# Adaptive-norm transformer block: four token mixers, gated merge, gated feed-forward network

A Trainium2 kernel in raw Bass, and a series of changes to it. Each change is traced through the code, then its result is given.

The kernel streams weight pieces from DRAM through the four slots of `RAW`; ACT copies each into `HI`, DVE subtracts to form `LO`, and PE multiplies with both halves to approach full fp32 precision. The opening phase runs four quarters: SP issues the `START` list of 64 modulation pieces and 8 key pieces, PE sums the modulation rows, and ACT and DVE turn them into the scale and shift of the normalised tokens in `H`. Modulation pieces, which are not split, cycle through seven buffers, two of which are `RAW` slots 2 and 3, while key pieces alternate between `RAW` slots 0 and 1. Afterwards window, gate, branch, output and feed-forward pieces pass through all four slots. Counting semaphores order the work, among them `landed` and `keys_landed` for arrivals, `hi_done` and `lo_done` for the split, `used` for the matmuls, and `mod1_used` for the modulation buffers.

## The inputs

The reference program's inputs, by name, type and shape:

~~~text
x: float32 [1, 256, 2048]
c: float32 [1, 2048]
ctx: float32 [1, 256, 2048]
c_ctx: float32 [2048]
w_mod: float32 [1, 2048, 12288]
b_mod: float32 [1, 12288]
g_mix: float32 [1, 2048]
g_ffn: float32 [1, 2048]
g_final: float32 [2048]
w_in: float32 [1, 2048, 4096]
w_pool: float32 [1, 4, 128, 128]
pool_scale: float32 [1, 512]
gmlp_ln_g: float32 [1, 512]
w_sp: float32 [1, 4, 128, 128]
b_sp: float32 [1, 4, 128]
conv_w: float32 [1, 4, 512]
conv_b: float32 [1, 512]
w_rg: float32 [1, 2, 4, 128, 128]
b_rg: float32 [1, 2, 512]
w_ig: float32 [1, 2, 4, 128, 128]
b_ig: float32 [1, 2, 512]
lru_lam: float32 [1, 2, 512]
rpb: float32 [1, 4, 15, 31]
w_branch: float32 [1, 4, 512, 2048]
w_gate: float32 [1, 2048, 4, 2048]
w_out: float32 [1, 2048, 2048]
w_ffn_gate: float32 [1, 2048, 5632]
w_ffn_up: float32 [1, 2048, 5632]
w_ffn_down: float32 [1, 5632, 2048]
~~~

## The kernel

This version passes the check below. Parts that the changes do not touch are left out, as marked.

~~~python
from contextlib import ExitStack
import numpy as np
import concourse.bass as bass
from concourse import mybir
F32 = mybir.dt.float32
F32R = mybir.dt.float32r
ALU = mybir.AluOpType
ACT = mybir.ActivationFunctionType
AX_X = mybir.AxisListType.X
P = 128
D = 2048
T = 256
KT = D // P
BW = 512
G4 = BW // P
NB = 4
DFF = 5632
FC = DFF // BW
RING = 4
PC = 2 * BW
GRID = 64
WIN_R, WIN_C = 8, 16
POOL_WINDOWS = (2, 4, 8, 16)
PAD = 8
ZW = T + 2 * PAD
CONV = 4
LW = T + CONV
EPS = 1e-6
MASKED = -1e30
NDR = 7
PITCH = 128
START = []
for _q in range(4):
    for _j in range(16):
        if _j in (9, 13):
            START.append(("keys", _q, _j // 13))
        START.append(("mod", _q, _j))
MOD_RING = 7
WIN0 = 0
MIX0 = WIN0 + 8 * 8
BLK = NB * 8 + NB * 2
OUT0 = MIX0 + 4 * BLK
FFN0 = OUT0 + 4 * 8
LOOP0 = FFN0 + 16
PRE0 = LOOP0 + (FC - 2) * 24
LAST0 = PRE0 + 24
ENDING = [(FC - 2, 0), (FC - 2, 1), (FC - 1, 0), (FC - 1, 1), (FC - 2, 2), (FC - 1, 2), (FC - 2, 3), (FC - 1, 3)]
S_POOL, S_U, S_V, S_LRU, S_LG, S_Q, S_K, S_VAL = range(8)
WIN_ORDER = (S_K, S_VAL, S_Q, S_LRU, S_POOL, S_V, S_U, S_LG)
PA_BMOD, PA_GMIX, PA_GFFN = 0, 96, 112
PB_PS, PB_CW, PB_CB, PB_BR, PB_BI, PB_LAM = 0, 4, 20, 24, 32, 40
PB_N = 48
CST_MASK, CST_N = 128, 192
ATT_A, ATT_B = 32, 49
POOL_AT = (58, 60, 62, 64)
SMALL_MM = 67
MOD2_0, EARLY, MOD_TILES = 24, 3, 3 * KT
MOD_AT = [[t for t in range(MOD_TILES) if 2 + t * (BLK - 2) // MOD_TILES == w] for w in range(BLK)]
LRU_AT = (71, 77, 83, 88)
class Own:
    def __init__(self, eng, sem):
        self.eng, self.sem, self.n, self.i, self.per = eng, sem, 0, None, 0
    def did(self, ins):
        ins.then_inc(self.sem, 1)
        self.n += 1
        return ins
    def wait(self, back=0):
        n = self.n - back
        self.eng.wait_ge(self.sem, n if self.i is None else n + self.i * self.per)
    def enter(self, i, first, per):
        self.i, self.per, self.n0 = i, per, self.n
        self.n -= first * per
    def leave(self, first, count):
        assert self.n + first * self.per - self.n0 == self.per, (self.n + first * self.per - self.n0, self.per)
        self.i = None
        self.n = self.n0 + count * self.per
def build(nc, x, c, ctx, c_ctx, w_mod, b_mod, g_mix, g_ffn, g_final, w_in, w_pool, pool_scale,
# ... lines 78 to 80 left out
    with ctxs:
        def sb(name, shape, dt=F32):
            return ctxs.enter_context(nc.sbuf_tensor(name, shape, dt))
        def sem(name):
            return ctxs.enter_context(nc.semaphore(name))
        RAW = sb("RAW", [P, RING, PC])
        HI = sb("HI", [P, RING, PC], F32R)
        LO = sb("LO", [P, RING, PC], F32R)
        H = sb("H", [P, 2, KT, 2, T], F32R)
        HX = H[:, 1, :, :, :]
        Y = H[:, 0, :, :, :]
        HID = H[:, 0, 0:G4, :, :]
        HIDL = H[:, 0, G4:2 * G4, :, :]
        SCF = sb("SCF", [P, 2, KT])
        CST = sb("CST", [P, CST_N])
        IDENT = CST[:, 0:P]
        PA = sb("PA", [P, P])
        PB = sb("PB", [P, PB_N])
# ... lines 99 to 102 left out
        EPSC = sb("EPSC", [P, 1])
        ST = sb("ST", [P, 64])
        LRC = sb("LRC", [P, 8, 8])
        MR = sb("MR", [P, 2, BW])
        ACCM = sb("ACCM", [P, 2, BW])
        ATT = sb("ATT", [P, 8704])
        XT = ATT[:, 0:8192].rearrange("p (s k t) -> p s k t", s=2, k=KT)
        PAROW = ATT[:, 8192:8320]
        PBROW = ATT[0:PB_N, 8320:8448]
        RP = ATT[0:NB * NDR, 8448:8576]
        KTT = ATT[:, 0:2048].rearrange("p (h t) -> p h t", h=G4)
        VAL = ATT[:, 2048:4096].rearrange("p (s n) -> p s n", s=4)
        QT = ATT[:, 4096:5120].rearrange("p (h t) -> p h t", h=G4)
        TB = ATT[:, 5120:6656].rearrange("p (h j n) -> p h j n", h=G4, j=6)
        PT = ATT[:, 6656:8704].rearrange("p (h j t) -> p h j t", h=2, j=4)
        S4 = ATT[:, 0:4096].rearrange("p (n e) -> p n e", n=NB)
        MG = ATT[:, 4096:8192].rearrange("p (f e) -> p f e", f=4)
        LT = ATT[:, 4096:8192].rearrange("p (u a e) -> p u a e", u=2, a=4)
        ACC = ATT[:, 0:4096].rearrange("p (n e) -> p n e", n=4)
        SG = ATT[:, 4096:5120]
        TG = ATT[:, 5120:6144]
        HD = ATT[:, 6144:7168]
        BR = sb("BR", [P, 12896])
        XTOK = BR[:, 0:8192].rearrange("p (s n) -> p s n", s=4)
        MROW = BR[:, 8192:9216]
        RAWX = BR[:, 9216:12288].rearrange("p (s e) -> p s e", s=3)
        CROW = BR[0:2 * KT, 8192:8320]
        SCP = BR[:, 12288:12800].rearrange("p (k n) -> p k n", k=KT)
        PICK = BR[:, 12800:12802]
        LP = BR[:, 0:2080].rearrange("p (g s w) -> p g s w", g=G4, s=2)
        LG = BR[:, 2080:3104]
        RC = BR[:, 2080:3104].rearrange("p (g t) -> p g t", g=G4)
        U = BR[:, 3104:4128].rearrange("p (g t) -> p g t", g=G4)
        V = BR[:, 4128:5152].rearrange("p (s n) -> p s n", s=2)
        ZP = BR[:, 5152:6240].rearrange("p (g w) -> p g w", g=G4)
        Z = BR[:, 6240:7264].rearrange("p (b e) -> p b e", b=2)
        YF = BR[:, 7264:8288].rearrange("p (g t) -> p g t", g=G4)
        PR = BR[:, 6240:8288].rearrange("p (u e) -> p u e", u=4)
        SW = BR[:, 8288:11360].rearrange("p (m n) -> p m n", m=24)
        WSPT = BR[:, 11360:11872].rearrange("p (g n) -> p g n", g=G4)
        LNG = BR[:, 11872:12384]
        BSP = BR[:, 12384:12896]
        HS = BR[:, 11360:11616]
        XM = BR[:, 0:4096].rearrange("p (s n) -> p s n", s=2)
        XMT = BR[:, 4096:8192].rearrange("p (k t) -> p k t", k=KT)
        DIAG = BR[:, 4096:6144].rearrange("p (k n) -> p k n", k=KT)
        ACCG = BR[:, 4096:6144].rearrange("p (m n) -> p m n", m=4)
        MR4 = BR[:, 8192:10240].rearrange("p (s e) -> p s e", s=4)
        ACCB = BR[:, 10368:11904].rearrange("p (s e) -> p s e", s=3)
        JUNK = ATT[:, 8192:8704]
        TMP = ATT[:, 7168:8192].rearrange("p (s n) -> p s n", s=2)
        DG = ATT[:, 7168:7424].rearrange("p (s n) -> p s n", s=2)
        GROW = (MR[:, 0, :], MR[:, 1, :], ACCM[:, 0, :], ACCM[:, 1, :])
        GROWS = (MR.rearrange("p s e -> p (s e)"), ACCM.rearrange("p s e -> p (s e)"))
        GFB = BR[:, 10368:12416]
        ONES = BR[:, 10240:10240 + P]
        OTOK = ATT[:, 0:4096].rearrange("p (n s e) -> p n s e", n=4, s=2)
        ps = ctxs.enter_context(nc.psum_tensor("ps", [P, 8, BW], F32))
        def pair(b):
            return ps[:, b:b + 2, :]
        def mod_raw(p):
            slot = p % MOD_RING
            extra = (MR.rearrange("p s e -> p (s e)"), ACCM.rearrange("p s e -> p (s e)"), RAW[:, 2, :], RAW[:, 3, :])
            return RAWX[:, slot, :] if slot < 3 else extra[slot - 3]
        def flat(ap):
            return ap.rearrange("p (b e) -> p b e", b=2)
        toeplitz = nc.dram_tensor("toeplitz_rows", [NB * NDR * GRID * PITCH], F32, kind="Internal").ap()
# ... lines 170 to 172 left out
        hi_done = sem("hi_done")
        lo_done = sem("lo_done")
        used = sem("piece_used")
        own_a, own_v = sem("act_own"), sem("dve_own")
        S = {}
        def s(name):
            if name not in S:
                S[name] = sem(name)
            return S[name]
        def view(w):
            return w.rearrange("(q t p) n -> p q t n", t=2, p=P)
        v_mod, v_in, v_out = view(w_mod[0]), view(w_in[0]), view(w_out[0])
        v_gate = w_gate[0].rearrange("(q t p) b n -> p q t (b n)", t=2, p=P)
        v_branch = w_branch[0].rearrange("b (q t p) n -> p (b q) t n", t=2, p=P)
        v_fg, v_fu, v_fd = view(w_ffn_gate[0]), view(w_ffn_up[0]), view(w_ffn_down[0])
        block = ctxs.enter_context(nc.Block())
        @block.sync
        def _(sp):
            def mod_piece(p, view, q, col):
                if p >= MOD_RING:
                    sp.wait_ge(s("mod1_used"), p - MOD_RING + 1)
                sp.dma_start(mod_raw(p).rearrange("p (t n) -> p t n", t=2),
                             view[:, q, :, col:col + BW]).then_inc(mod1_landed[p % MOD_RING], 16)
            def key_piece(p):
                if p >= 2:
                    sp.wait_ge(lo_done, p - 2 + 1 + 4)
                sp.dma_start(RAW[:, p % 2, :].rearrange("p (t n) -> p t n", t=2),
                             v_in[:, p, :, S_K * BW:(S_K + 1) * BW]).then_inc(keys_landed[p % 2], 16)
            def piece(p, j, view, q, col):
                sp.wait_ge(lo_done, p + 1)
                sp.dma_start(RAW[:, j % RING, :].rearrange("p (t n) -> p t n", t=2),
                             view[:, q, :, bass.ds(col, BW)]).then_inc(landed[j % RING], 16)
            sp.dma_start(CROW[0:KT, :], c[0].rearrange("(a n) -> a n", n=P)).then_inc(s("crow_in"), 16)
            sp.dma_start(CROW[KT:2 * KT, :], c_ctx.rearrange("(a n) -> a n", n=P)).then_inc(s("crow_in"), 16)
            sp.dma_start(CST[:, :], cst).then_inc(s("cst_in"), 16)
            tokens = (ctx[0, 0:P, :], ctx[0, P:T, :], x[0, 0:P, :], x[0, P:T, :])
            for k in range(4):
                sp.dma_start(XTOK[:, k, :], tokens[k]).then_inc(s(f"tokens{k}"), 16)
            for kind, q, j in START:
                if kind == "mod":
                    mod_piece(16 * q + j, v_mod, j % 8, (1 - j // 8) * D + q * BW)
                else:
                    key_piece(2 * q + j)
            for n, sl in enumerate(WIN_ORDER):
                if n == 0:
                    continue
                for j in range(8):
                    if n == 1 and j == 0:
                        sp.wait_ge(lo_done, 8 + 4)
                    if n == 1 and j in (2, 3):
                        sp.wait_ge(s("mod1_used"), 64)
                    piece(WIN0 + 8 * n + j, j, v_in, j, sl * BW)
            def gates(f, base):
                with sp.Fori(0, NB) as n:
                    for j in range(8):
                        piece(base + n * 8 + j, j, v_gate, j, n * D + f * BW)
            def branches(f, base):
                for j in range(8):
                    piece(base + 32 + j, j, v_branch, j, f * BW)
            with sp.Fori(0, 4) as f:
                gates(f, MIX0 + f * BLK)
                branches(f, MIX0 + f * BLK)
            with sp.Fori(0, 4) as n:
                for j in range(8):
                    piece(OUT0 + n * 8 + j, j, v_out, j, n * BW)
            for j in range(8):
                piece(FFN0 + j, j, v_fg, j, 0)
            for j in range(8):
                piece(FFN0 + 8 + j, j, v_fu, j, 0)
            with sp.Fori(1, FC - 1) as m:
                base = LOOP0 - 24 + m * 24
                for j in range(8):
                    piece(base + j, j, v_fg, j, m * BW)
                for j in range(8):
                    sp.wait_ge(lo_done, base + 8 + j + 1)
                    sp.dma_start(RAW[:, j % RING, :].rearrange("p (t n) -> p t n", t=2),
                                 v_fd[:, bass.ds(m * 2 - 2 + j % 2, 1), :, j // 2 * BW:j // 2 * BW + BW])\
                        .then_inc(landed[j % RING], 16)
                for j in range(8):
                    piece(base + 16 + j, j, v_fu, j, m * BW)
            for j in range(8):
                piece(PRE0 + j, j, v_fg, j, (FC - 1) * BW)
            for j in range(8):
                piece(PRE0 + 8 + j, j, v_fu, j, (FC - 1) * BW)
            for i, (m, n) in enumerate(ENDING):
                for j in range(2):
                    piece(PRE0 + 16 + 2 * i + j, 2 * i + j, v_fd, 2 * m + j, n * BW)
            for half in range(2):
                for t in range(2):
                    sp.wait_ge(s(f"rows_done{t}"), half + 1)
                    cols = slice(half * D // 2, (half + 1) * D // 2)
                    sp.dma_start(out[0, t * P:(t + 1) * P, cols].rearrange("p (n e) -> p n e", n=2),
                                 OTOK[:, 2 * half:2 * half + 2, t, :]).then_inc(s(f"stored{t}"), 16)
            for t in range(2):
                sp.wait_ge(s(f"stored{t}"), 32)
        @block.gpsimd
        def _(pool):
# ... lines 270 to 278 left out
]
# ... lines 280 to 304 left out
            def mod_group(g, slots, ring, landed):
                for k in range(KT):
                    pool.wait_ge(s("mod_used"), g * KT + (k + 3 - ring))
                    pool.dma_start(slots[:, k % ring, :], w_mod[0, k * P:(k + 1) * P, bass.ds(2 * D + g * BW, BW)])\
                        .then_inc(s(f"{landed}{k % ring}"), 16)
# ... lines 310 to 325 left out
        def _(act):
            own = Own(act, own_a)
            def key_high(p):
                act.wait_ge(keys_landed[p % 2], 16 * (p // 2 + 1))
                act.wait_ge(used, p + 1)
                act.activation(HI[:, p % RING, :], RAW[:, p % 2, :], ACT.Copy).then_inc(hi_done, 1)
            def high(base4, j):
                act.wait_ge(landed[j % RING], base4 * 16 + 16 * (j // 4 + 1 - 8 // RING))
                act.wait_ge(used, base4 * 4 + j + 1)
                act.activation(HI[:, j % RING, :], RAW[:, j % RING, :], ACT.Copy).then_inc(hi_done, 1)
            act.wait_ge(s("consts_set"), 1)
            act.wait_ge(s("c_turned"), 1)
            act.activation(ST[:, 16:48], ps[:, 6, 0:2 * KT], ACT.Sigmoid).then_inc(s("sigc"), 1)
            def input_context(q):
                act.wait_ge(s("mod1_read"), 2 * (q // 2) + 2)
                if q == 0:
                    act.wait_ge(s("xt_act"), 8)
                    act.wait_ge(s("xt_dve"), 8)
                for k in (2 * q, 2 * q + 1):
                    i = act.activation(XT[:, 0, k, :], XT[:, 0, k, :], ACT.Identity, scale=A1[:, k, 1:2], bias=MC1[:, k, 1:2])
                i.then_inc(s("hc_float"), 1)
            def input_high(q):
                act.wait_ge(s("hc_float"), q + 1)
                act.wait_ge(s("h_float"), q + 1)
                act.activation(H[:, :, 2 * q:2 * q + 2, 0, :], XT[:, :, 2 * q:2 * q + 2, :], ACT.Copy).then_inc(s("h_hi"), 1)
            for k in range(4):
                act.wait_ge(s(f"tokens{k}"), 16)
                act.activation(ATT[:, k * D:(k + 1) * D], XTOK[:, k, :], ACT.Square, accum_out=ST[:, k:k + 1])\
                    .then_inc(s("ssq"), 1)
            act.wait_ge(s("ssq"), 4)
            act.activation(ST[:, 4:8], ST[:, 0:4], ACT.Sqrt, bias=EPSC[:, 0:1], scale=1.0 / D).then_inc(s("rms"), 1)
            for b in range(0, 16, 2):
                act.wait_ge(s("x_turned"), b + 1)
                act.activation(XT[:, b // 8, b % 4 * 4:b % 4 * 4 + 4, b // 4 % 2 * P:b // 4 % 2 * P + P],
                               ps[:, b % 4, :].rearrange("p (k t) -> p k t", k=4), ACT.Copy).then_inc(s("xt_act"), 1)
            for q in range(4):
                for part in range(2):
                    act.wait_ge(s("mod1_used"), 16 * q + 8 * part + 8)
                    if q:
                        act.wait_ge(s("mod1_turned"), 2 * q - 1 + part)
                    act.activation(MROW[:, part * BW:(part + 1) * BW], ps[:, 4 + part, :], ACT.Copy).then_inc(s("mrow"), 1)
                    if part == 0:
                        for t in range(2):
                            key_high(2 * q + t)
                for t in range(2):
                    input_context(2 * q + t)
                    input_high(2 * q + t)
            def evac_win(n):
                act.wait_ge(used, WIN0 + 8 * n + 8 + 4)
                sl = WIN_ORDER[n]
                if sl in (S_K, S_VAL, S_Q) and n < 2:
                    act.wait_ge(s("h_lo"), 8)
                if sl == S_K:
                    i = act.activation(KTT, ps[:, 0:4, :], ACT.Copy)
                elif sl == S_VAL:
                    i = act.activation(VAL, ps[:, 4:8, :], ACT.Copy)
                elif sl == S_Q:
                    i = act.activation(flat(ATT[:, 4096:5120]), pair(0), ACT.Copy, scale=float(P) ** -0.5)
                elif sl == S_LRU:
                    for g in range(G4):
                        i = act.activation(LP[:, g, :, 2:2 + T], ps[:, 4 + g, :].rearrange("p (s t) -> p s t", s=2), ACT.Copy)
                elif sl == S_POOL:
                    for b in range(2):
                        i = act.activation(ZP[:, 2 * b:2 * b + 2, PAD:PAD + T],
                                           ps[:, b, :].rearrange("p (g t) -> p g t", g=2), ACT.Copy)
                elif sl == S_V:
                    i = act.activation(V, pair(2), ACT.Copy)
                elif sl == S_U:
                    i = act.activation(flat(BR[:, 3104:4128]), pair(0), ACT.Copy)
                else:
                    act.wait_ge(s("pooled"), 1)
                    i = act.activation(flat(LG), pair(2), ACT.Copy)
                i.then_inc(s("win_read"), 1)
            def gate(f, n, b):
                act.wait_ge(used, f * BLK + (MIX0 + 8 * n + 8 + 4))
                if not isinstance(f, int):
                    act.wait_ge(s("merge_add"), f * 4 + (n + 1 - 4))
                elif n == 0:
                    act.wait_ge(s("att_out"), 4)
                elif n == 3:
                    act.wait_ge(s("gelu_made"), 1)
                act.activation(flat(S4[:, n, :]), pair(b), ACT.Sigmoid).then_inc(s("gate_read"), 1)
            def straight(w):
                if w % 8 == 3 and 8 < w < 68:
                    evac_win(w // 8 - 1)
                if w == 18:
# ... lines 412 to 489 left out
            def merged_high(f):
                act.wait_ge(s("merge_add"), 4 * f + 4)
                act.wait_ge(used, MIX0 + 3 * BLK + 32 + 4)
                act.activation(HX[:, 4 * f:4 * f + 4, 0, :], MG[:, f, :].rearrange("p (k t) -> p k t", k=4), ACT.Copy)\
                    .then_inc(s("mg_hi"), 1)
            def gate1_rows(half):
                act.wait_ge(s("gate1_spread"), 1)
                act.activation(GROWS[half], pair(4 + 2 * half).rearrange("p b e -> p (b e)"), ACT.Copy).then_inc(s("gate1_rows"), 1)
# ... lines 498 to 504 left out
            def x_columns(n):
                act.wait_ge(s("xm_turned"), n + 1)
                act.activation(XMT[:, 4 * n:4 * n + 4, :].rearrange("p k t -> p (k t)"),
                               pair(4 + 2 * (n % 2)).rearrange("p b e -> p (b e)"), ACT.Copy).then_inc(s("xmt_set"), 1)
            merged_high(0)
            for n in range(4):
                for j in range(8):
# ... lines 512 to 515 left out
                    if w in (7, 8):
                        gate1_rows(w - 7)
                    if n and j == 6:
                        square(n - 1)
                    if n and j == 7:
                        x_columns(n - 1)
            high(FFN0 // 4, 0)
# ... lines 523 to 537 left out
            def ffn_gate(m, last):
                act.wait_ge(used, last + 1 + 4)
                if isinstance(m, int) and m == 0:
                    act.wait_ge(s("h2_lo"), 8)
                else:
                    act.wait_ge(s("ffn_gate_read"), m)
                act.activation(flat(SG), pair(0), ACT.Sigmoid).then_inc(s("ffn_sig"), 1)
            def hidden_high(m, hid=HID):
                act.wait_ge(s("hid_turned"), m + 1)
                act.activation(hid[:, :, 0, :], pair(2).rearrange("p b (k t) -> p (b k) t", k=2), ACT.Copy).then_inc(s("hid_hi"), 1)
# ... lines 548 to 582 left out
        def _(dve):
            own = Own(dve, own_v)
            tt, ts, stt = dve.tensor_tensor, dve.tensor_scalar, dve.scalar_tensor_tensor
            def key_low(p):
                dve.wait_ge(hi_done, p + 1)
                tt(LO[:, p % RING, :], RAW[:, p % 2, :], HI[:, p % RING, :], ALU.subtract).then_inc(lo_done, 1)
            def low(p, j):
                dve.wait_ge(hi_done, p + 1)
                tt(LO[:, j % RING, :], RAW[:, j % RING, :], HI[:, j % RING, :], ALU.subtract).then_inc(lo_done, 1)
            dve.memset(EPSC[:, :], EPS).then_inc(lo_done, 1)
            dve.memset(ST[:, 57:58], 0.0).then_inc(lo_done, 1)
            dve.memset(ST[:, 55:56], 0.0).then_inc(s("mod_used"), 1)
            dve.memset(ST[:, 56:57], 0.0).then_inc(s("mod_used"), 1)
            dve.memset(ST[:, 48:49], 0.0).then_inc(lo_done, 1)
            dve.memset(ST[:, 49:50], 0.0).then_inc(lo_done, 1)
            dve.memset(RP, 0.0).then_inc(s("rp_zero"), 1)
            own.did(dve.memset(SCP, 0.0)); own.wait()
            dve.wait_ge(s("cst_in"), 16)
            own.did(dve.reduce_sum(PICK, IDENT.rearrange("p (g j) -> p j g", g=4)[:, 0:2, :], AX_X)); own.wait()
            dve.wait_ge(lo_done, 4)
            dve.memset(ST[:, 50:51], 0.0).then_inc(s("consts_set"), 1)
            dve.wait_ge(s("sigc"), 1)
# ... lines 605 to 607 left out
            dve.tensor_copy(SCP[:, :, 0:2], SCF[:, :, :].rearrange("p w k -> p k w")).then_inc(s("sc_set"), 1)
            def mod1_columns(q, part):
                dve.wait_ge(s("mod1_turned"), 2 * q + part + 1)
                rows = ps[:, 7, 64 + 16 * q + 8 * part:72 + 16 * q + 8 * part].rearrange("p (k w) -> p k w", w=2)
                k0 = (1 - part) * KT + 4 * q
                bias = PA[:, PA_BMOD + k0:PA_BMOD + k0 + 4]
                tt(MC1[:, k0:k0 + 4, :], rows, bias.unsqueeze(2).to_broadcast([P, 4, 2]), ALU.add).then_inc(s("mod1_read"), 1)
                dve.wait_ge(s("mod1_read"), 2 * q + part + 1)
                if part == 0:
                    own.did(stt(A1[:, 4 * q:4 * q + 4, :], MC1[:, k0:k0 + 4, :], 1.0,
                                PA[:, PA_GMIX + 4 * q:PA_GMIX + 4 * q + 4].unsqueeze(2).to_broadcast([P, 4, 2]), ALU.add, ALU.mult))
                    own.wait()
            def input_float(q):
                if q == 0:
                    dve.wait_ge(s("xt_act"), 8)
                    dve.wait_ge(s("xt_dve"), 8)
                for k in (2 * q, 2 * q + 1):
                    i = ts(XT[:, 1, k, :], XT[:, 1, k, :], A1[:, k, 0:1], MC1[:, k, 0:1], ALU.mult, ALU.add)
                i.then_inc(s("h_float"), 1)
            def input_low(q):
                dve.wait_ge(s("h_hi"), q + 1)
                tt(H[:, :, 2 * q:2 * q + 2, 1, :], XT[:, :, 2 * q:2 * q + 2, :], H[:, :, 2 * q:2 * q + 2, 0, :],
                   ALU.subtract).then_inc(s("h_lo"), 1)
            dve.wait_ge(s("rms"), 1)
            own.did(dve.reciprocal(ST[:, 4:8], ST[:, 4:8])); own.wait()
            for k in range(4):
                ts(XTOK[:, k, :], XTOK[:, k, :], ST[:, 4 + k:5 + k], None, ALU.mult).then_inc(s("rows_scaled"), 1)
            for b in range(1, 16, 2):
                dve.wait_ge(s("x_turned"), b + 1)
                dve.tensor_copy(XT[:, b // 8, b % 4 * 4:b % 4 * 4 + 4, b // 4 % 2 * P:b // 4 % 2 * P + P],
                                ps[:, b % 4, :].rearrange("p (k t) -> p k t", k=4)).then_inc(s("xt_dve"), 1)
            dve.wait_ge(s("params_turned"), 1)
            own.did(dve.tensor_copy(PA[:, :], ps[:, 6, 0:P]))
            own.did(dve.tensor_copy(PB[:, :], ps[:, 7, 0:PB_N]))
            own.wait()
            dve.memset(ST[:, 51:52], 0.0).then_inc(s("params"), 1)
            for q in range(4):
                for part in range(2):
                    mod1_columns(q, part)
                    if part == 0:
                        for t in range(2):
                            key_low(2 * q + t)
                for t in range(2):
                    input_float(2 * q + t)
                for t in range(2):
                    input_low(2 * q + t)
            dve.memset(ST[:, 52:53], 0.0).then_inc(s("h_free"), 1)
            own.did(dve.memset(LP[:, :, :, 0:2], 0.0))
            own.did(dve.memset(LP[:, :, :, 2 + T:LW], 0.0))
            own.did(dve.memset(ZP[:, :, 0:PAD], 0.0))
            own.did(dve.memset(ZP[:, :, PAD + T:ZW], 0.0))
            def split_low(hi_sem, n, lo, src, hi_ap, done):
                dve.wait_ge(s(hi_sem), n)
                tt(lo, src, hi_ap, ALU.subtract).then_inc(s(done), 1)
            def mod_tile(g, k, acc):
                if isinstance(g, int) and g < EARLY:
                    src = MR[:, k % 2, :]
                    dve.wait_ge(s(f"mod_landed{k % 2}"), g * (KT // 2 * 16) + 16 * (k // 2 + 1))
                else:
                    src = MR4[:, k % 4, :]
                    dve.wait_ge(s(f"mod4_landed{k % 4}"), g * (KT // 4 * 16) + 16 * (k // 4 + 1 - EARLY * KT // 4))
                if k:
                    dve.wait_ge(s("mod_used"), g * KT + (k + 2))
                    i = stt(acc, src, SCF[:, 0, k:k + 1], acc, ALU.mult, ALU.add)
                else:
                    i = ts(acc, src, SCF[:, 0, k:k + 1], None, ALU.mult)
                i.then_inc(s("mod_used"), 1)
            def mod_columns(g, bank):
                dve.wait_ge(s("mod_turned"), g + 1)
                sums = MC2[:, bass.ds(g * 4, 4)]
                own.did(dve.reduce_sum(sums, ps[:, bank, :].rearrange("p (k n) -> p k n", k=4), AX_X))
                own.wait()
                tt(sums, sums, PA[:, bass.ds(g * 4 + 32, 4)], ALU.add).then_inc(s("mod_read"), 1)
            def straight(w):
                if MOD2_0 <= w < MOD2_0 + EARLY * KT:
                    mod_tile((w - MOD2_0) // 16, (w - MOD2_0) % 16, ACCM[:, (w - MOD2_0) // 16 % 2, :])
                if w in (47, 63):
                    mod_columns((w - 47) // 16, 0)
                if w == 20:
                    dve.wait_ge(s("explam"), 1)
                    own.did(ts(LRC[:, 2, :], LRC[:, 1, :], 2.0, None, ALU.add)); own.wait()
# ... lines 689 to 781 left out
                for g in range(G4):
                    if w == LRU_AT[g] + 6:
                        z = Z[:, g % 2, :]
                        for d in range(2):
                            n = 2 * g + d
                            R, I, TH, EA = (LT[:, d, k, :] for k in range(4))
# ... lines 788 to 792 left out
                    if w == LRU_AT[g] + 8:
                        for d in range(2):
                            n = 2 * g + d
                            R, I, TH, EA = (LT[:, d, k, :] for k in range(4))
# ... lines 797 to 868 left out
            def merged_low(f):
                split_low("mg_hi", f + 1, HX[:, 4 * f:4 * f + 4, 1, :], MG[:, f, :].rearrange("p (k t) -> p k t", k=4),
                          HX[:, 4 * f:4 * f + 4, 0, :], "mg_lo")
            def a2():
                dve.wait_ge(s("mod_read"), 12)
                stt(A2[:, :], MC2[:, 2 * KT:3 * KT], 1.0, PA[:, PA_GFFN:PA_GFFN + KT], ALU.add, ALU.mult).then_inc(s("a2"), 1)
            def gate1_spread():
                dve.wait_ge(s("mod_read"), 4)
                tt(DIAG, IDENT.unsqueeze(1).to_broadcast([P, KT, P]), MC2[:, 0:KT].unsqueeze(2).to_broadcast([P, KT, P]),
                   ALU.mult).then_inc(s("gate1_diag"), 1)
# ... lines 879 to 888 left out
            for n in range(4):
                for j in range(8):
                    low(OUT0 + 8 * n + j, j)
                    if n == 0 and j < 3:
                        if j == 0:
                            merge(3, 3, 2)
# ... lines 895 to 897 left out
                    if 8 * n + j == 17:
                        mod_columns(11, 6)
                    if n and j == 3:
                        residual(n - 1)
                    if n == 2 and j >= 4:
                        dve.memset(ACC[:, j - 4, :], 0.0).then_inc(s("down_read"), 1)
            a2()
# ... lines 905 to 918 left out
            RSTD = ps[:, 4, 0:T]
            def h2_low(q):
                split_low("h2_hi", q + 1, HX[:, 2 * q:2 * q + 2, 1, :], flat(MG[:, q // 2, q % 2 * 512:q % 2 * 512 + 512]),
                          HX[:, 2 * q:2 * q + 2, 0, :], "h2_lo")
# ... lines 923 to 932 left out
            def ffn_gated(m):
                dve.wait_ge(s("ffn_sig"), m + 1)
                tt(flat(TG), pair(0), flat(SG), ALU.mult).then_inc(s("ffn_gate_read"), 1)
            def hidden(m, last):
                dve.wait_ge(used, last + 1 + 4)
                dve.wait_ge(s("ffn_gate_read"), m + 1)
                tt(flat(HD), pair(2), flat(TG), ALU.mult).then_inc(s("hid_float"), 1)
            def hidden_low(m, hid=HID):
                dve.wait_ge(s("hid_hi"), m + 1)
                tt(hid[:, :, 1, :], pair(2).rearrange("p b (k t) -> p (b k) t", k=2), hid[:, :, 0, :], ALU.subtract)\
                    .then_inc(s("hid_lo"), 1)
            def down(m, n, last):
                dve.wait_ge(used, last + 1 + 4)
                dve.wait_ge(s("down_read"), m * 4 + (n + 1))
                tt(flat(ACC[:, n, :]), pair(4 + 2 * (n % 2)), flat(ACC[:, n, :]), ALU.add).then_inc(s("down_read"), 1)
            for w in range(9, 16):
                low(FFN0 + w, w)
                if w == 12:
                    ffn_gated(0)
            def chunk(m, mod):
                base = LOOP0 - 24 + m * 24
                for w in range(24):
                    low(base + w, w)
                    if mod and w >= 8:
                        mod_tile(m + 11, w - 8, ACCG[:, bass.ds(m - 1, 1), :].rearrange("p o n -> p (o n)"))
                    if w == 3:
# ... lines 959 to 970 left out
            def gate2_rows(half):
                dve.wait_ge(s("bias_in"), 32)
                dve.wait_ge(s("gate2_spread"), half + 1)
                own.did(tt(GROWS[half], pair(4 + 2 * half).rearrange("p b e -> p (b e)"), GROWS[half], ALU.add))
                own.wait()
                dve.memset(ST[:, 60 + half:61 + half], 0.0).then_inc(s("gate2_rows"), 1)
            def final_add(n):
                acc = ACC[:, n, :].rearrange("p (s e) -> p s e", s=2)
                xm = XM[:, :, n * BW:(n + 1) * BW]
                own.did(tt(acc, acc, GROW[n].unsqueeze(1).to_broadcast([P, 2, BW]), ALU.mult)); own.wait()
                own.did(tt(xm, xm, acc, ALU.add)); own.wait()
# ... lines 982 to 1027 left out
        def _(pe):
            mm = pe.matmul
            def turn(o, src, start=True):
                n = src.shape[0]
                return mm(o, src, IDENT[0:n, 0:n], start=start, stop=True, is_transpose=True, skip_group_check=True)
            def rows3(o, wh, wl, xh, xl, first, last):
                mm(o, wh, xh, start=first, stop=False, skip_group_check=True)
                mm(o, wh, xl, start=False, stop=False, skip_group_check=True)
                return mm(o, wl, xh, start=False, stop=last, skip_group_check=True)
            def ready(p):
                pe.wait_ge(lo_done, p + 1 + 4)
            def weights(j, t, f):
                a = slice(t * BW + f * P, t * BW + f * P + P)
                return HI[:, j % RING, a], LO[:, j % RING, a]
            def piece(p, j, moving, outs, k0, first, last):
                ready(p)
                for t in range(2):
                    xh, xl = moving(k0 + t)
                    for f in range(4):
                        o, opens = outs(f)
                        i = rows3(o, *weights(j, t, f), xh, xl, first and t == 0 and opens, last and t == 1)
                i.then_inc(used, 1)
            def piece_rows(p, j, lhs, outs, k0, first, last):
                ready(p)
                for t in range(2):
                    wh, wl = HI[:, j % RING, t * BW:(t + 1) * BW], LO[:, j % RING, t * BW:(t + 1) * BW]
                    for q, o in enumerate(outs):
                        xh, xl = lhs(k0 + t, q)
                        mm(o, xh, wh, start=first and t == 0, stop=False, skip_group_check=True)
                        mm(o, xh, wl, start=False, stop=False, skip_group_check=True)
                        i = mm(o, xl, wh, start=False, stop=last and t == 1, skip_group_check=True)
                i.then_inc(used, 1)
            def halves(b):
                return lambda f: (ps[:, b + f // 2, f % 2 * T:f % 2 * T + T], f % 2 == 0)
            def banks(b):
                return lambda f: (ps[:, b + f, :], True)
            def both(k):
                return H[:, :, k, 0, :], H[:, :, k, 1, :]
            def only_x(k):
                return HX[:, k, 0, :], HX[:, k, 1, :]
            def turned_tokens(k, q):
                a = slice(q % 2 * P, q % 2 * P + P)
                return H[:, q // 2, k, 0, a], H[:, q // 2, k, 1, a]
# ... lines 1071 to 1075 left out
            def params_turn():
                pe.wait_ge(s("rows_in"), 16 * 9)
                pe.wait_ge(s("siluc"), 1)
                turn(ps[:, 6, 0:P], PAROW)
                turn(ps[:, 7, 0:PB_N], PBROW).then_inc(s("params_turned"), 1)
# ... lines 1081 to 1088 left out
            def mod_pair(q, i):
                part, p = i // 4, 16 * q + 2 * i
                for p1 in (p, p + 1):
                    pe.wait_ge(mod1_landed[p1 % MOD_RING], 16 * (p1 // MOD_RING + 1))
                if q and i % 4 == 0:
                    pe.wait_ge(s("mrow"), 2 * q - 1 + part)
                for g in range(4):
                    k = 4 * (i % 4) + g
                    m = mm(ps[32 * g:32 * g + 32, 4 + part, :], SCP[:, k, :], mod_raw(p + g // 2)[:, g % 2 * BW:(g % 2 + 1) * BW],
                           start=i % 4 == 0, stop=i % 4 == 3, skip_group_check=True, tile_position=(0, 32 * g))
                m.then_inc(s("mod1_used"), 2)
            def mod1_turn(q, part):
                pe.wait_ge(s("mrow"), 2 * q + part + 1)
                pe.wait_ge(s("params"), 1)
                if q + part:
                    pe.wait_ge(s("mod1_read"), 2 * q + part)
                for k in range(4):
                    c = 64 + 16 * q + 8 * part + 2 * k
                    m = mm(ps[:, 7, c:c + 2], MROW[:, part * BW + k * P:part * BW + (k + 1) * P], PICK,
                           start=True, stop=True, skip_group_check=True)
                m.then_inc(s("mod1_turned"), 1)
            def keys(q):
                for j in range(2):
                    p, k0 = 2 * q + j, 4 * q + 2 * j
                    pe.wait_ge(s("h_lo"), p + 1)
                    ready(p)
                    for t in range(2):
                        for f in range(4):
                            i = rows3(ps[:, f, :], *weights(p, t, f), *both(k0 + t), p + t == 0, p == 7 and t == 1)
                            if t == 1 and f == 3:
                                i.then_inc(used, 1)
                            yield
# ... lines 1121 to 1130 left out
            for q in range(1, 4):
                work = keys(q - 1)
                for i in range(8):
                    mod_pair(q, i)
# ... lines 1135 to 1141 left out
            mod1_turn(3, 1)
            for _ in keys(3):
                pass
            def mod_turn(g, acc, bank):
                pe.wait_ge(s("mod_used"), g * KT + (KT + 2))
                for k in range(4):
                    i = turn(ps[:, bank, k * P:(k + 1) * P], acc[:, k * P:(k + 1) * P], start=k == 0)
                i.then_inc(s("mod_turned"), 1)
# ... lines 1150 to 1214 left out
            for n, sl in enumerate(WIN_ORDER):
# ... lines 1216 to 1223 left out
                for j in range(8):
# ... lines 1225 to 1234 left out
                    straight(8 * n + j)
                    if sl == S_LRU and j == 7:
                        mm(ps[:, 3, 0:2], IDENT, CST[:, 0:2], start=True, stop=True, skip_group_check=True).then_inc(s("h_last_read"), 1)
            def gate_group(base, n):
                for j in range(8):
                    piece(base + 8 * n + j, j, only_x, halves(2 * (n % 2)), 2 * j, j == 0, j == 7)
                    yield 8 * n + j
            def branch_group(base, n):
                for j in range(2):
                    piece(base + 32 + 2 * n + j, 2 * n + j, lambda k: (Y[:, k, 0, :], Y[:, k, 1, :]), halves(2 * (n % 2)),
                          4 * n + 2 * j, j == 0, j == 1)
# ... lines 1246 to 1279 left out
            def tokens_of(src):
                return lambda k, q: (src[:, k, 0, q * P:q * P + P], src[:, k, 1, q * P:q * P + P])
            def row_banks(b):
                return [ps[:, b, :], ps[:, b + 1, :]]
            def gate1_spread():
                pe.wait_ge(s("gate1_diag"), 1)
                pe.wait_ge(s("mod_read"), 11)
                for n in range(4):
                    i = mm(ps[:, 4 + n, :], ONES, DIAG[:, 4 * n:4 * n + 4, :], start=True, stop=True)
                i.then_inc(s("gate1_spread"), 1)
# ... lines 1290 to 1302 left out
            for n in range(4):
# ... lines 1304 to 1307 left out
                for j in range(8):
                    if n == 0 and j % 2 == 0:
                        pe.wait_ge(s("mg_lo"), j // 2 + 1)
                    piece_rows(OUT0 + 8 * n + j, j, tokens_of(HX), row_banks(2 * (n % 2)), 2 * j, j == 0, j == 7)
                    if 8 * n + j == 4:
                        gate1_spread()
                    if 8 * n + j == 12:
                        pe.wait_ge(s("gate1_rows"), 2)
                        mod_turn(11, ACCB[:, 2, :], 6)
                    if n and j == 3:
                        xm_turn(n - 1)
            xm_turn(3)
# ... lines 1320 to 1328 left out
            def down_group(p, i, n, hid=HID, first=True, last=True):
                for j in range(2):
                    piece_rows(p + j, 2 * i + j, tokens_of(hid), row_banks(4 + 2 * (n % 2)), 2 * j, first and j == 0, last and j == 1)
            def hidden_turn(m):
                pe.wait_ge(s("hid_float"), m + 1)
# ... lines 1334 to 1344 left out
            def up_pieces(m, base):
                pe.wait_ge(s("hid_lo"), m)
                for j in range(8):
                    piece_rows(base + j, j, tokens_of(HX), row_banks(2), 2 * j, j == 0, j == 7)
# ... lines 1349 to 1364 left out
            for i, (m, n) in enumerate(ENDING):
                if m == FC - 2 and n < 2:
                    pe.wait_ge(s("gate2_rows"), n + 1)
                elif m == FC - 2:
# ... lines 1369 to 1374 left out
_INS = ['x', 'c', 'ctx', 'c_ctx', 'w_mod', 'b_mod', 'g_mix', 'g_ffn', 'g_final', 'w_in', 'w_pool', 'pool_scale',
        'gmlp_ln_g', 'w_sp', 'b_sp', 'conv_w', 'conv_b', 'w_rg', 'b_rg', 'w_ig', 'b_ig', 'lru_lam', 'rpb',
        'w_branch', 'w_gate', 'w_out', 'w_ffn_gate', 'w_ffn_up', 'w_ffn_down']
def shape_constants():
# ... lines 1379 to 1383 left out
    cst[:, CST_MASK:CST_MASK + GRID] = np.tile(np.where(ok, 0.0, MASKED), (2, 1))
# ... lines 1385 to 1387 left out
def kernel(**inputs):
# ... lines 1389 to 1393 left out
    for name, a in [(n, inputs[n]) for n in _INS] + [("cst", cst), ("rc", rc)]:
        a = np.ascontiguousarray(a)
        arrays[f"in_{name}"] = a
        args.append(nc.dram_tensor(f"in_{name}", a.shape, mybir.dt.from_np(a.dtype), kind="ExternalInput").ap())
    args.append(nc.dram_tensor("out_0", (1, T, D), F32, kind="ExternalOutput").ap())
# ... lines 1399 to 1402 left out
~~~

## The check

Each version is built for the chip and then run in the instruction-level simulator with its race detector on. The run must end, and the outputs must be finite and agree with the reference within bounds. A version can fail by a data race (a PSUM bank conflict among them), a semaphore race, a deadlock, NaN or inf, wrong values, a read of memory that it has not written, or a refusal by the build. The simulator fills memory that was never written with NaN and refuses most reads of bytes that still belong to an earlier tile.

## Change 1, to the kernel above

~~~diff
--- before.py
+++ after.py
@@ -29,12 +29,13 @@
 MASKED = -1e30
 NDR = 7
 PITCH = 128
-START = []
-for _q in range(4):
+START = [("mod", 0, j) for j in range(16)]
+for _q in range(3):
     for _j in range(16):
-        if _j in (9, 13):
-            START.append(("keys", _q, _j // 13))
-        START.append(("mod", _q, _j))
+        if _j in (1, 5):
+            START.append(("keys", _q, _j // 5))
+        START.append(("mod", _q + 1, _j))
+START += [("keys", 3, 0), ("keys", 3, 1)]
 MOD_RING = 7
 WIN0 = 0
 MIX0 = WIN0 + 8 * 8
@@ -213,6 +214,8 @@
                     mod_piece(16 * q + j, v_mod, j % 8, (1 - j // 8) * D + q * BW)
                 else:
                     key_piece(2 * q + j)
+            sp.wait_ge(s("mod1_used"), 64)
+            sp.wait_ge(lo_done, 8 + 4)
             for n, sl in enumerate(WIN_ORDER):
                 if n == 0:
                     continue
@@ -364,12 +367,11 @@
                     if q:
                         act.wait_ge(s("mod1_turned"), 2 * q - 1 + part)
                     act.activation(MROW[:, part * BW:(part + 1) * BW], ps[:, 4 + part, :], ACT.Copy).then_inc(s("mrow"), 1)
-                    if part == 0:
-                        for t in range(2):
-                            key_high(2 * q + t)
                 for t in range(2):
                     input_context(2 * q + t)
                     input_high(2 * q + t)
+                for t in range(2):
+                    key_high(2 * q + t)
             def evac_win(n):
                 act.wait_ge(used, WIN0 + 8 * n + 8 + 4)
                 sl = WIN_ORDER[n]
@@ -644,13 +646,12 @@
             for q in range(4):
                 for part in range(2):
                     mod1_columns(q, part)
-                    if part == 0:
-                        for t in range(2):
-                            key_low(2 * q + t)
                 for t in range(2):
                     input_float(2 * q + t)
                 for t in range(2):
                     input_low(2 * q + t)
+                for t in range(2):
+                    key_low(2 * q + t)
             dve.memset(ST[:, 52:53], 0.0).then_inc(s("h_free"), 1)
             own.did(dve.memset(LP[:, :, :, 0:2], 0.0))
             own.did(dve.memset(LP[:, :, :, 2 + T:LW], 0.0))
~~~

The change issues each quarter's key pieces later among the modulation pieces in `START`, moves `key_high` and `key_low` behind the input conversions, and adds two waits before the window loads. Two things are to be checked: whether every wait in the new issue order, down to `lo_done` at 12, can be met by transfers already issued, and whether `key_high` and `key_low` still handle each piece once, in matching order.

`START` now holds pieces 0 to 15, then each later quarter's pieces with key pieces ahead of entries 1 and 5, then keys 6 and 7. `mod_piece(p)` asks `mod1_used` for `p - 6`. Key 1 stands behind piece 20, which asks 14, and quarter 0's eight `mod_pair` calls give 16; piece 16q+4 likewise asks 16q-2. So both pieces of `keys(q - 1)` go out without any pair of quarter q. Key 2 stands behind piece 32 and asks `lo_done` for 5, that is `key_low(0)`, which needs quarter 0's inputs and key 0; quarter 1's pieces, on which PE works meanwhile, are all issued. At the end 32 pairs make 64, and four memsets plus eight `key_low` make 12.

The calls cover p = 0 to 7 once each on ACT and on DVE, ascending, so `hi_done` at `p + 1` means piece p. DVE runs both `input_float` before `input_low`, so `input_high` gets `h_float` and no circle forms. `RAW[:, p % 2, :]` is refilled only after `key_low(p - 2)`, and `key_high(p)` waits for `used` at `p + 1` before writing `HI`.

Verdict: it passes the check.

Result: the version passed the check.

## Change 2, on top of change 1

~~~diff
--- before.py
+++ after.py
@@ -220,10 +220,6 @@
                 if n == 0:
                     continue
                 for j in range(8):
-                    if n == 1 and j == 0:
-                        sp.wait_ge(lo_done, 8 + 4)
-                    if n == 1 and j in (2, 3):
-                        sp.wait_ge(s("mod1_used"), 64)
                     piece(WIN0 + 8 * n + j, j, v_in, j, sl * BW)
             def gates(f, base):
                 with sp.Fori(0, NB) as n:
@@ -367,6 +363,9 @@
                     if q:
                         act.wait_ge(s("mod1_turned"), 2 * q - 1 + part)
                     act.activation(MROW[:, part * BW:(part + 1) * BW], ps[:, 4 + part, :], ACT.Copy).then_inc(s("mrow"), 1)
+                    if part == 0:
+                        for t in range(2):
+                            key_high(2 * q + t)
                 for t in range(2):
                     input_context(2 * q + t)
                     input_high(2 * q + t)
~~~

The change removes the `n == 1` waits from the window loop and adds `key_high` calls after the first `MROW` copy, beside those after the input conversions. Two things are to be checked: whether `hi_done` counts each key piece once, so that `key_low` and `low` read finished `HI` slots, and whether every `key_high` reads `RAW[:, p % 2, :]` while it still holds piece `p`.

In quarter 0 ACT now runs `key_high(0)` after the first `MROW` copy and again directly after `input_high(1)`. Both write `HI[:, 0, :]` and both add to `hi_done`. On DVE `key_low(0)` follows `input_low(1)`, which waits for `h_hi` at 2, the increment of `input_high(1)`; its own wait is `hi_done` at 1, met by the first call. DVE is thus ordered behind ACT only up to `input_high(1)`. ACT's next instruction is the repeat, which writes slot 0 while `key_low(0)` reads it. Its wait for `used` at 1 was met before, so it holds nothing back. This is a data race on `HI`.

The repeat also reads `RAW[:, 0, :]` behind `keys_landed[0]` at 16, and `key_piece(2)` refills that slot once `lo_done` is 5, without regard to the repeat. While slot 0 holds piece 0 the rewritten values are equal, but no wait keeps it there. This second fault comes later, since `lo_done` reaches 5 only when `key_low(0)` has finished. The deleted `n == 1` waits add no fault: the pair before the loop stays.

Verdict: it fails with a data race.

Result: the version failed with a data race.

~~~text
RaceCondition: Single-core race (core 0)
READ(HI) without proper synchronization with prior op WRITE(HI) which is Activation instruction #25, but this READ is only synchronized with Activation instructions through #24.
Prior Instruction I-1331 : ACT Activation wait:S[piece_used]>=1 out=[dt.float32r@HI_set:[[4096, 128], [1, 1024]]] in=[dt.float32@RAW_set:[[4096, 128], [1, 1024]], 0, 1, 0] func=ActivationFunctionType.Copy  update:S[hi_done]++1
Current Instruction I-2795 : DVE TensorTensor wait:S[hi_done]>=1 out=[dt.float32r@LO_set:[[4096, 128], [1, 1024]]] in=[dt.float32@RAW_set:[[4096, 128], [1, 1024]], dt.float32r@HI_set:[[4096, 128], [1, 1024]]] op=AluOpType.subtract  update:S[lo_done]++1
~~~

## Change 3, on top of change 1

~~~diff
--- before.py
+++ after.py
@@ -220,10 +220,6 @@
                 if n == 0:
                     continue
                 for j in range(8):
-                    if n == 1 and j == 0:
-                        sp.wait_ge(lo_done, 8 + 4)
-                    if n == 1 and j in (2, 3):
-                        sp.wait_ge(s("mod1_used"), 64)
                     piece(WIN0 + 8 * n + j, j, v_in, j, sl * BW)
             def gates(f, base):
                 with sp.Fori(0, NB) as n:
~~~

The change deletes the waits on `lo_done` and `mod1_used` that the window loop makes at `n == 1`, keeping the pair placed before the loop. Two things are to be checked: whether the remaining `mod1_used` wait orders every window load of `RAW` slots 2 and 3 after the modulation matmuls, and whether the remaining `lo_done` wait orders loads of slots 0 and 1 after the last `key_low`.

`mod_raw` maps pieces with `p % MOD_RING` 5 and 6 to `RAW[:, 2, :]` and `RAW[:, 3, :]`; the last are 61 and 62, read by `mod_pair(3, 6)` and `mod_pair(3, 7)`. Each pair adds 2 to `mod1_used`, so 32 pairs make exactly 64, and the last increment sits on the last matmul of `mod_pair(3, 7)`. The Trainium skill's page "TensorE: Matmul & The Clock Gate" states that matmuls complete in program order. SP passes `sp.wait_ge(s("mod1_used"), 64)` before it issues any window load, so both slots are free.

`lo_done` gets 4 from memsets and 1 from each of eight `key_low` calls, so 12 is reached only with `key_low(7)`. Each `key_low` waited for its `key_high`, so both readers of slots 0 and 1 are finished when SP passes `sp.wait_ge(lo_done, 8 + 4)`. Counts never fall, so asking again at `n == 1` could hold nothing back. Within the loop, piece 12 returns to slot 0 and waits for `lo_done` at 13, the increment of `low` for piece 8; every later refill follows its slot's previous split by the same `p + 1`.

Verdict: it passes the check.

Result: the version passed the check.

## Change 4, on top of change 3

~~~diff
--- before.py
+++ after.py
@@ -214,8 +214,6 @@
                     mod_piece(16 * q + j, v_mod, j % 8, (1 - j // 8) * D + q * BW)
                 else:
                     key_piece(2 * q + j)
-            sp.wait_ge(s("mod1_used"), 64)
-            sp.wait_ge(lo_done, 8 + 4)
             for n, sl in enumerate(WIN_ORDER):
                 if n == 0:
                     continue
~~~

The change deletes the waits on `mod1_used` and `lo_done` that stand between the `START` loop and the window loads. Two things are to be checked: whether the `lo_done` wait inside `piece` alone keeps window loads out of `RAW` slots 0 and 1 until their last key pieces are split, and whether loads into slots 2 and 3 still follow the `mod_pair` matmuls that read them.

`START` ends with key pieces 6 and 7; `key_piece(6)` writes `RAW[:, 0, :]` behind `lo_done` at 9 and `key_piece(7)` writes slot 1 behind 10. The next load SP issues is window piece 8, also into slot 0, and `piece` asks only `sp.wait_ge(lo_done, p + 1)`, again 9. Four memsets plus `key_low(0)` to `key_low(4)` make 9, so this wait says nothing of piece 6, whose `key_low(6)` is the eleventh increment. No wait between the two loads looks at `keys_landed[0]` reaching 64. Both run on the SP queue, and the Trainium skill's page "DMA: Bandwidth & Descriptors" states that a later descriptor may finish its write before an earlier one. Two unordered writes meet in slot 0, and on a chip piece 8 can replace piece 6 before `key_high(6)` reads it.

Slots 2 and 3 stay ordered: pieces 10 and 11 wait for `lo_done` at 11 and 12. `key_low(6)` follows `mod1_columns(3, 1)`, hence `mod1_turn(3, 1)`, hence the `MROW` copy that waits for `mod1_used` at 64. The data race is met first in slot 0; piece 9, which asks 10 as `key_piece(7)` does, repeats it in slot 1.

Verdict: it fails with a data race.

Result: the version failed with a data race.

~~~text
RaceCondition: Single-core race (core 0)
WRITE(RAW) without proper synchronization with prior op WRITE(RAW) that updates keys_landed0 to 64, but this WRITE only waited on keys_landed0 >= 48. Both are SDMA packets (numbered per (queue, engine) ring, over the whole run, in the order their producers registered them): prior is packets on HWDGE queue of SP (qSPDynamicHW) engines 0,1,2,3,4,5,6,7,8,9,10,11,12,13,14,15 (#77 on engine 0); current is packets on HWDGE queue of SP (qSPDynamicHW) engines 0,1,2,3,4,5,6,7,8,9,10,11,12,13,14,15 (#79 on engine 0): same ring (engine 0), but no packet from #77 up to (not including) #79 carries DMB or W [cut]
[cut]
~~~

## Change 5, to the kernel above

~~~diff
--- before.py
+++ after.py
@@ -213,6 +213,8 @@
                     mod_piece(16 * q + j, v_mod, j % 8, (1 - j // 8) * D + q * BW)
                 else:
                     key_piece(2 * q + j)
+            sp.wait_ge(s("mod1_used"), 64)
+            sp.wait_ge(lo_done, 8 + 4)
             for n, sl in enumerate(WIN_ORDER):
                 if n == 0:
                     continue
~~~

The change adds waits for `mod1_used` at 64 and `lo_done` at 12 between the `START` loop and the window loads, keeping the waits inside the loop. Two things are to be checked: whether both counts can be reached using only transfers issued before these waits, and whether every window load, now issued later, still follows the last reads of its `RAW` slot.

`START` lists 64 modulation pieces and 8 key pieces, all issued before the added waits. Each `mod_pair` adds 2 to `mod1_used` and there are 32, which makes 64; `lo_done` gets four memset increments and eight from `key_low`, which makes 12. What feeds these counts waits on signals of the opening phase, among them `mod1_landed`, `mrow`, `keys_landed`, `hi_done`, and `used` up to 8, which the key matmuls raise from 4 on. In the printed lines the `landed` semaphores of window loads are awaited only in `high`, which the printed quarter loops of ACT never call, and PE's `WIN_ORDER` loop stands behind `keys(3)`. So holding window loads back starves nothing.

Every window load keeps its own waits and goes out behind two more. With `lo_done` at 12, `key_low(7)` has read slot 1 and `key_low(6)` slot 0. With `mod1_used` at 64, pieces 61 and 62 in slots 2 and 3 have been multiplied. Window piece 8 therefore finds slot 0 free, as do pieces 9 to 11 their slots, and piece 12 waits for `lo_done` at 13, the split of piece 8 from the same slot.

Verdict: it passes the check.

Result: the version passed the check.
